# A change to a kernel

A Trainium2 kernel in raw Bass for eight cores. Each change is traced through the code before it is run; then its result is given, and at the end why.

## The inputs

From the reference program:

~~~python
D_MODEL = 1024
BATCH = 16
SEQ = 256
DEPTH = 1
DEC_BATCH = 4
DEC_SEQ = 1024
PAST_LEN = 256
GRID_W = 64
HEAD_DIM = 64
N_Q_HEADS = 8
N_KV_HEADS = 2
GQA_GROUP = N_Q_HEADS // N_KV_HEADS
Q_W = N_Q_HEADS * HEAD_DIM
KV_W = N_KV_HEADS * HEAD_DIM
LRU_W = 512
LRU_BLOCKS = 8
LRU_BW = LRU_W // LRU_BLOCKS
LRU_C = 8.0
CONV_W = 4
MIX_W = Q_W + LRU_W
IN_W = Q_W + 2 * KV_W + 2 * LRU_W
D_FF = 4 * D_MODEL
WINDOW = 128
BLK = 128
ROT_HALF = HEAD_DIM // 2
N_FREQ = ROT_HALF // 2
ROPE_THETA = 10000.0
NORM_EPS = 1e-6
NEG_INF = -1e30
def setup_inputs(seed: int = 0) -> dict:
    key = jax.random.key(seed)
    ks = jax.random.split(key, 32)
    n = jax.random.normal
    f32 = jnp.float32
    u = jax.random.uniform(ks[20], (DEPTH, 2, LRU_W), f32, minval=0.9, maxval=0.999)
    s = u ** (1.0 / LRU_C)
    lam = jnp.log(s) - jnp.log1p(-s)
    return {
        "x_prompt": n(ks[0], (BATCH, SEQ, D_MODEL), f32),
        "x_sample": n(ks[1], (DEC_BATCH, DEC_SEQ, D_MODEL), f32),
        "c": n(ks[2], (DEC_BATCH, D_MODEL), f32),
        "cache_k": n(ks[3], (DEC_BATCH, DEPTH, PAST_LEN, N_KV_HEADS, HEAD_DIM), f32),
        "cache_v": n(ks[4], (DEC_BATCH, DEPTH, PAST_LEN, N_KV_HEADS, HEAD_DIM), f32),
        "state_lru": n(ks[5], (DEC_BATCH, DEPTH, 2, LRU_W), f32),
        "c_ctx": n(ks[6], (D_MODEL,), f32),
        "mod_w": n(ks[7], (DEPTH, D_MODEL, 6 * D_MODEL), f32) * (0.5 * D_MODEL ** -0.5),
        "mod_b": n(ks[8], (DEPTH, 6 * D_MODEL), f32) * 0.02,
        "g_pre_mix": 1.0 + 0.05 * n(ks[9], (DEPTH, D_MODEL), f32),
        "g_post_mix": 1.0 + 0.05 * n(ks[10], (DEPTH, D_MODEL), f32),
        "g_pre_mlp": 1.0 + 0.05 * n(ks[11], (DEPTH, D_MODEL), f32),
        "g_post_mlp": 1.0 + 0.05 * n(ks[12], (DEPTH, D_MODEL), f32),
        "w_in": n(ks[13], (DEPTH, D_MODEL, IN_W), f32) * D_MODEL ** -0.5,
        "w_out": n(ks[14], (DEPTH, MIX_W, D_MODEL), f32) * MIX_W ** -0.5,
        "attn_sink": 0.5 * n(ks[15], (DEPTH, N_Q_HEADS), f32),
        "conv_w": n(ks[16], (DEPTH, CONV_W, LRU_W), f32) * CONV_W ** -0.5,
        "conv_b": 0.02 * n(ks[17], (DEPTH, LRU_W), f32),
        "lru_w_r": n(ks[18], (DEPTH, 2, LRU_BLOCKS, LRU_BW, LRU_BW), f32) * LRU_BW ** -0.5,
        "lru_b_r": 0.02 * n(ks[19], (DEPTH, 2, LRU_W), f32),
        "lru_w_i": n(ks[21], (DEPTH, 2, LRU_BLOCKS, LRU_BW, LRU_BW), f32) * LRU_BW ** -0.5,
        "lru_b_i": 0.02 * n(ks[22], (DEPTH, 2, LRU_W), f32),
        "lru_lam": lam,
        "mlp_w_up": n(ks[23], (DEPTH, D_MODEL, D_FF), f32) * D_MODEL ** -0.5,
        "mlp_w_down": n(ks[24], (DEPTH, D_FF, D_MODEL), f32) * D_FF ** -0.5,
    }
~~~

## The kernel

This version passes the check below. Parts that the changes do not touch are left out, as marked.

~~~python
import numpy as np
from contextlib import ExitStack
import concourse.bass as bass
import concourse.mybir as mybir
from concourse.bass_utils import run_bass_kernel_spmd
F32 = mybir.dt.float32
BF16 = mybir.dt.bfloat16
AF = mybir.ActivationFunctionType
ALU = mybir.AluOpType
D = 1024
NT = 1024
NTT = 8
DFF = 4096
V_CONVW = 0
V_CONVB = 16
V_BR = 20
V_BI = 28
V_LAM = 36
V_H0 = 44
V_FLAG = 52
V_CTXB = 53
V_C1 = 54
V_MB = 64
V_GP = 80
NVEC = 88
V_HC1 = 88
V_HBR = 96
V_HBI = 104
NVEC2 = 112
MOD = {4: ("gate", 0), 5: ("gate", 1), 6: ("shift", 0), 7: ("shift", 1), 8: ("scale", 0), 9: ("scale", 1), 10: ("gate", 0), 11: ("gate", 1)}
MOD_BUF = [0, 1, 2, 3, 4, 5, 6, 5, 6, 5, 6, 5]
MODW_USE = [1, 1, 1, 1, 1, 1, 1, 2, 2, 3, 3, 4]
MB_IDX = {4: 0, 5: 1, 8: 2, 9: 3, 10: 4, 11: 5}
UNITS = []
for _i in range(8):
# ... lines 36 to 40 left out
NU = len(UNITS)
FIRST = [min(k for k, u in enumerate(UNITS) if u[0] == m) for m in range(16)]
LAST = [max(k for k, u in enumerate(UNITS) if u[0] == m) for m in range(16)]
NPT = 10
PV_AT = {LAST[m] + 2 + c: (m, c) for m in range(16) for c in range(4)}
NORM_AT = {LAST[m] + 7: m for m in range(16)}
MIXT_AT = {LAST[2 * i + 1] + 9: i for i in range(8)}
MIXC_AT = {LAST[2 * i + 1] + 10: i for i in range(8)}
NSTEP = NU + 12
LRU_AT = {"gate0": 0, "gate1": 2, "gate2": 4, "gate3": 6, "a": 8, "a2": 9, "sqrt": 11, "ux": 12, "u": 14, "scan0": 16, "scan1": 18, "sum": 19,
          "lx0": 1, "lx1": 5, "edges": 7, "conv0": 8, "tap0": 10, "tap1": 13, "tap2": 17, "xcb": 18}
STEPS = [[] for _ in range(NSTEP)]
# ... lines 53 to 56 left out
                STEPS[20 * (_c - 1) + 4 + _off].append((_what, _c + 1))
        else:
            STEPS[20 * (_c - 1) + 4 + _off].append((_what, _c))
RP_AT = {1: 5, 3: 6, 5: 7, 7: 8, 9: 9}
MOD_AT = {6: 4, 10: 5, 22: 6, 28: 7, 36: 8, 42: 9, 50: 10, 56: 11}
PRE = [("lx", n) for n in range(4)] + [("lg", m) for m in range(4)]
for _m in range(4, 8):
    PRE += [("gate", 2 * _m - 8), ("gate", 2 * _m - 7), ("lg", _m)]
PRE += [("rp", j) for j in range(5)] + [("kv", t) for t in range(8)]
GEN = []
for _t in range(NSTEP):
    for _what, _c in STEPS[_t]:
        if _what[:4] == "gate":
            GEN += [("gate", 8 * _c + 2 * int(_what[4])), ("gate", 8 * _c + 2 * int(_what[4]) + 1)]
        if _what in ("lx0", "lx1"):
            GEN.append(("lx", 2 * _c + int(_what[2])))
    if _t in RP_AT:
        GEN.append(("rp", RP_AT[_t]))
    if _t in MOD_AT:
        GEN.append(("mod", MOD_AT[_t]))
BANK = {use: k % 8 for k, use in enumerate(PRE)}
BANK.update({use: 6 + k % 2 for k, use in enumerate(GEN)})
BEFORE = {b: a for a, b in zip(PRE, PRE[8:])}
BEFORE.update({b: a for a, b in zip(GEN, GEN[2:])})
UPS = [(4 * pc + cc, th) for pc in range(8) for th in range(2) for cc in range(4)]
def build():
    nc = bass.Bass("TRN2", target_bir_lowering=False)
    def din(name, shape, dt=F32):
        return nc.dram_tensor(name, list(shape), dt, kind="ExternalInput").ap()
    def dout(name, shape, dt=F32):
        return nc.dram_tensor(name, list(shape), dt, kind="ExternalOutput").ap()
# ... lines 88 to 95 left out
    wlg_d = din("w_lg_p", [128, 8 * 512])
# ... lines 97 to 107 left out
    gatew_d = din("gatew", [128, 16 * 128])
# ... lines 109 to 112 left out
    x1s_d = nc.dram_tensor("x1_scratch", [NT, D], F32).ap()
    cv_src = cv_d.rearrange("(b p) n -> p b n", p=128)
    with ExitStack() as stack:
        def sb(name, shape, dt):
            return stack.enter_context(nc.sbuf_tensor(name, list(shape), dt))
        def sem(name):
            return stack.enter_context(nc.semaphore(name))
        def sems(name, n):
            return [sem("%s%d" % (name, i)) for i in range(n)]
        XA = sb("XA", [128, 16384], F32)
        XB = sb("XB", [128, 16384], F32)
        RC = sb("RC", [128, 8, 1024], BF16)
        RD = sb("RD", [128, 8, 1024], BF16)
        RF = sb("RF", [128, 4, 1024], F32)
        STG = sb("STG", [128, 4, 1024], F32)
        HB = sb("HB", [128, 2, 1024], BF16)
        ident = sb("identb", [128, 128], BF16)
        identf = sb("identf", [128, 128], F32)
        gatew = sb("gatew_s", [128, 16, 128], BF16)
# ... lines 132 to 139 left out
        DEN = sb("den", [128, 2, 4], F32)
        RI = sb("ri", [128, 2, 4], F32)
        FS = sb("FS", [128, 32], F32)
        PS = [stack.enter_context(nc.psum_tensor("ps%d" % i, [128, 1024], F32)) for i in range(4)]
        def bank(b):
            return PS[b // 2][:, (b % 2) * 512:(b % 2) * 512 + 512]
        def carve(region, off_b, nbytes, dt, pattern=None, **kw):
            ap = region[:, off_b // 4:(off_b + nbytes) // 4]
            if dt != F32:
                ap = ap.bitcast(dt)
            if pattern:
                ap = ap.rearrange(pattern, **kw)
            return ap
        wlx = carve(XA, 0, 8192, BF16, "p (k n) -> p k n", k=8)
        wlg = carve(XA, 8192, 8192, BF16, "p (k n) -> p k n", k=8)
# ... lines 155 to 161 left out
        MBR = [MBR0[:, :], carve(XA, 63488, 2048, F32)]
        actT = XA[:, :].bitcast(BF16).rearrange("p (c n) -> p c n", c=32)
        LXB = [carve(XB, i * 4160, 4144, F32, "p (s n) -> p s n", s=4) for i in range(2)]
        XC = [carve(XB, 8320, 4096, F32), STG[:, 3, :]]
        XCB = [carve(XB, 12416, 2048, BF16), HB[:, 0, :]]
# ... lines 167 to 169 left out
        HS = [carve(XB, 26752 + i * 4096, 4096, F32) for i in range(2)]
        GLG = carve(XB, 34944, 8192, BF16, "p (c n) -> p c n", c=4)
        kT = carve(XB, 43136, 2560, BF16)
        V = carve(XB, 45696, 2600, BF16, "p (b g n) -> p b g n", b=10, g=2)
        KVS = [carve(XB, 48320 + 1024 * t, 1024, F32) for t in range(8)]
        RPC = [carve(XA, 8192 + 4096 * i, 2048, F32) for i in range(2)] + [carve(XA, 28672, 2048, F32)]
        RPS = [carve(XA, 10240 + 4096 * i, 2048, F32) for i in range(2)] + [carve(XA, 30720, 2048, F32)]
        PT = [carve(XB, 56512 + 1024 * i, 1024, BF16) for i in range(8)] + [carve(XA, 59904 + 1024 * i, 1024, BF16) for i in range(2)]
        wdn = XB[:, :].bitcast(BF16).rearrange("p (c n) -> p c n", c=32)
        RDH = [RD[:, 4 * i:4 * i + 4, :].rearrange("p a n -> p (a n)") for i in range(2)]
        A32 = carve(XA, 32768, 8192, BF16)
        A48 = carve(XA, 49152, 8192, BF16)
        STG23 = STG[:, 2:4, :].bitcast(BF16).rearrange("p a n -> p (a n)")
        MODW = [carve(XB, i * 8192, 8192, BF16) for i in range(4)] + [RDH[0], A32, A48]
        hT = RC
        h2T = RC
        mixT = RD
        XS = [STG[:, i, :] for i in range(4)] + [RF[:, i, :] for i in range(4)]
        WUP = [A48, A32, STG23, RDH[0], RDH[1], STG23, RDH[0], RDH[1]]
        gg1, gs2, shift2, gg2 = (RF[:, i, :] for i in range(4))
        MOD_DST = {4: gg1, 5: gg1, 6: shift2, 7: shift2, 8: gs2, 9: gs2, 10: gg2, 11: gg2}
        ckst = HB[:, 0, :].bitcast(F32)
        X1 = [carve(XA, 4096 * t, 4096, F32) for t in range(4)] + [carve(XB, 49152 + 4096 * t, 4096, F32) for t in range(4)]
        ET = [carve(XA, 40960 + 4096 * t, 4096, F32) for t in range(2)]
        EU = [STG[:, 0, :], STG[:, 1, :]]
        RL = [STG[:, i // 2, (i % 2) * 512:(i % 2) * 512 + 512] for i in range(4)]
        EJ = carve(XA, 57344, 2048, BF16)
        MIXS = [HB[:, 1, 512 * i:512 * i + 512] for i in range(2)]
        FST = HB[:, 1, :].bitcast(F32)[0:32, 0:128]
        fl = vecs[:, V_FLAG:V_FLAG + 1]
        def vcol(n):
            return vecs[:, n:n + 1]
        d_vecs, d_cvs, d_ident, d_identf, d_sinks, d_rope = (sem(n) for n in ("d_vecs", "d_cvs", "d_ident", "d_identf", "d_sinks", "d_rope"))
        d_masks, d_gatew, d_wkv, d_wq, d_wlx, d_wlg, d_wout, d_cv, d_ck = (sem(n) for n in ("d_masks", "d_gatew", "d_wkv", "d_wq", "d_wlx", "d_wlg", "d_wout", "d_cv", "d_ck"))
        d_modw, d_gb, d_mbr = sems("d_modw", 7), sem("d_gb"), sems("d_mbr", 2)
        d_xa, d_kvo, d_xe, d_x1s = sems("d_xa", 2), sem("d_kvo"), sems("d_xe", 2), sems("d_x1s", 8)
        d_wup, d_wdn, d_xg, d_y = sems("d_wup", 8), sem("d_wdn"), sems("d_xg", 2), sems("d_y", 2)
        d_nst = sem("d_nst")
        silu_ok, silub_ok, gemc_ok, modc_ok, gemv_ok, modadd, mod_ok = (sem(n) for n in ("silu_ok", "silub_ok", "gemc_ok", "modc_ok", "gemv_ok", "modadd", "mod_ok"))
        lam_ok, vec_ok, sinke_ok, vones_ok, ckt_ok, kctx_ok = (sem(n) for n in ("lam_ok", "vec_ok", "sinke_ok", "vones_ok", "ckt_ok", "kctx_ok"))
        a_sq, a_ln, a_rstd, a_xs, a_tr, a_hTa, a_hTd = (sem(n) for n in ("a_sq", "a_ln", "a_rstd", "a_xs", "a_tr", "a_hTa", "a_hTd"))
        kv_mm, kv_cp, v_cp, rp_mm, rp_rd, rp_s, rp_out, lg_mm, glg_ok = (sem(n) for n in ("kv_mm", "kv_cp", "v_cp", "rp_mm", "rp_rd", "rp_s", "rp_out", "lg_mm", "glg_ok"))
        s_ok, p_ok, pv_ok, den_ok, rec_ok, mixa_ok, mixt_ok, mixc_ok = (sem(n) for n in ("s_ok", "p_ok", "pv_ok", "den_ok", "rec_ok", "mixa_ok", "mixt_ok", "mixc_ok"))
        lx_mm, lx_cp, lx_edge, conv0, conv, xcb_ok, gate_mm, tanh_ok, aexp, a2_ok, sqrt_ok, usx_ok, u_ok, hs_ok, fs_ok, hsum, mixl_ok, lx_edge2 = (
            sem(n) for n in ("lx_mm", "lx_cp", "lx_edge", "conv0", "conv", "xcb_ok", "gate_mm", "tanh_ok", "aexp", "a2_ok", "sqrt_ok", "usx_ok", "u_ok", "hs_ok", "fs_ok", "hsum", "mixl_ok", "lx_edge2"))
# ... lines 215 to 218 left out
        def pe_gemc(pe, n):
            pe.wait_ge(d_modw[n], 16)
            wt = MODW[n].rearrange("p (k n) -> p k n", k=8)
            for j in range(4):
                for k in range(8):
                    ins = pe.matmul(bank(7)[:, 4 * n + j:4 * n + j + 1], lhsT=wt[:, k, j * 128:(j + 1) * 128], rhs=siluT[:, k:k + 1], start=k == 0, stop=k == 7)
            ins.then_inc(gemc_ok, 1)
        def pe_gemv(pe, n, b):
            pe.wait_ge(d_modw[MOD_BUF[n]], 16 * MODW_USE[n])
            wt = MODW[MOD_BUF[n]].rearrange("p (k n) -> p k n", k=8)
            for k in range(8):
                ins = pe.matmul(bank(b), lhsT=siluB[:, k, :], rhs=wt[:, k, :], start=k == 0, stop=k == 7)
            ins.then_inc(gemv_ok, 1)
        def pe_before(pe, use):
            before = BEFORE.get(use)
            if before is None:
                return
            kind, n = before
            if kind == "lx":
                pe.wait_ge(lx_cp, n + 1)
            elif kind == "gate":
                pe.wait_ge(tanh_ok, n + 1)
            elif kind == "mod":
                pe.wait_ge(modadd, n - 3)
            elif kind == "rp":
                pe.wait_ge(rp_rd, 2 * n + 2)
            elif kind == "lg":
                pe.wait_ge(glg_ok, n + 1)
            elif kind == "kv":
                pe.wait_ge(kv_cp, n + 1)
        def pe_xT(pe, q):
            g, k = q // 8, q % 8
            if k == 0:
                pe.wait_ge(a_xs, 4 * g + 4)
            if q >= 7:
                done = q - 7
                pe.wait_ge(a_hTd if done % 2 else a_hTa, done // 2 + 1)
            for t in range(4):
                ins = pe.transpose(out=bank(q % 7)[:, t * 128:(t + 1) * 128], in_=XS[4 * g + t][:, k * 128:(k + 1) * 128], identity=identf[:])
            ins.then_inc(a_tr, 1)
        def pe_proj(pe, out, wt, col, th, done):
            for k in range(8):
                ins = pe.matmul(out, lhsT=wt[:, k, col:col + 128], rhs=hT[:, k, th * 512:(th + 1) * 512], start=k == 0, stop=k == 7)
            ins.then_inc(done, 1)
        def pe_rp(pe, j):
            th, jj = j // 5, j % 5
            b = BANK[("rp", j)]
            pe_before(pe, ("rp", j))
            if jj == 0:
                pe_proj(pe, bank(b), wkv, 0, th, rp_mm)
            else:
                pe_proj(pe, bank(b), wq, (jj - 1) * 128, th, rp_mm)
        def pe_lx(pe, c, th):
            pe_before(pe, ("lx", 2 * c + th))
            pe_proj(pe, bank(BANK[("lx", 2 * c + th)]), wlx, c * 128, th, lx_mm)
        def pe_lg(pe, m):
            pe_before(pe, ("lg", m))
            pe_proj(pe, bank(BANK[("lg", m)]), wlg, (m // 2) * 128, m % 2, lg_mm)
        def pe_gates(pe, c, r):
            gi, th = r // 2, r % 2
            if r == 0:
                pe.wait_ge(xcb_ok, c + 1)
            for dd in range(2):
                use = ("gate", 8 * c + 2 * r + dd)
                pe_before(pe, use)
                pe.matmul(bank(BANK[use]), lhsT=gatew[:, (gi * 2 + dd) * 4 + c, :], rhs=XCB[c % 2][:, th * 512:(th + 1) * 512], start=True, stop=True).then_inc(gate_mm, 1)
        def pe_S(pe, k):
            m, col, slot, ctx = UNITS[k]
            i, g = m // 2, m % 2
            if k >= 3:
                pe.wait_ge(p_ok, k - 2)
            out = bank(k % 3).rearrange("p (c n) -> p c n", c=4)
            ins = pe.matmul(out, lhsT=kT[g * 64:(g + 1) * 64, col:col + 128], rhs=qT[g * 64:(g + 1) * 64, :, i * 128:(i + 1) * 128], start=True, stop=slot is None)
            if slot is not None:
                mk = masks[:, (i % 2) * 2 + slot, :].unsqueeze(1).broadcast_to([128, 4, 128])
                ins = pe.matmul(out, lhsT=ident[:], rhs=mk, start=False, stop=True)
            ins.then_inc(s_ok, 1)
        def pe_PV(pe, m, c):
            g = m % 2
            if c == 0:
                pe.wait_ge(p_ok, LAST[m] + 1)
                if m >= 2:
                    pe.wait_ge(mixa_ok, m - 1)
            for k in range(FIRST[m], LAST[m] + 1):
                vb = UNITS[k][1] // 128
                ins = pe.matmul(bank(3 + g)[:, c * 65:c * 65 + 65], lhsT=PT[k % NPT][:, c * 128:(c + 1) * 128], rhs=V[:, vb, g, :], start=k == FIRST[m], stop=k == LAST[m])
            ins.then_inc(pv_ok, 1)
        def pe_mixT(pe, i):
            pe.wait_ge(mixa_ok, 2 * i + 2)
            if i >= 1:
                pe.wait_ge(mixc_ok, i)
            bb = bank(5).bitcast(BF16)
            for c in range(4):
                ins = pe.transpose(out=bb[:, c * 128:(c + 1) * 128], in_=MIXS[i % 2][:, c * 128:(c + 1) * 128], identity=ident[:])
            ins.then_inc(mixt_ok, 1)
        def tensor_program(pe):
# ... lines 315 to 328 left out
            pe.wait_ge(d_wlx, 16)
            for n in range(4):
                pe_lx(pe, n // 2, n % 2)
            pe.wait_ge(d_wlg, 16)
            for m in range(8):
                if m == 4:
                    pe.wait_ge(d_gatew, 16)
                if m >= 4:
                    pe_gates(pe, 0, m - 4)
                pe_lg(pe, m)
            pe.wait_ge(d_wkv, 16)
            pe.wait_ge(d_wq, 16)
            for j in range(5):
# ... lines 342 to 344 left out
                for k in range(8):
                    ins = pe.matmul(bank(BANK[("kv", t)])[:, 0:256], lhsT=hT[:, k, t * 128:(t + 1) * 128], rhs=wkv[:, k, 0:256], start=k == 0, stop=k == 7)
                ins.then_inc(kv_mm, 1)
            pe.wait_ge(d_ident, 16)
            pe.wait_ge(d_masks, 16)
            pe.wait_ge(glg_ok, 8)
            pe.wait_ge(rp_out, 5)
            pe.wait_ge(silub_ok, 8)
            pe.wait_ge(v_cp, 8)
            pe.wait_ge(kv_cp, 8)
            pe.wait_ge(d_cv, 32)
            pe.wait_ge(vones_ok, 1)
            pe_S(pe, 0)
            pe_S(pe, 1)
            for t in range(NSTEP):
                if t + 2 == FIRST[6]:
                    pe.wait_ge(rp_out, 6)
                if t + 2 == FIRST[8]:
                    pe.wait_ge(rp_out, 10)
                if t + 2 < NU:
                    pe_S(pe, t + 2)
                for what, c in STEPS[t]:
                    if what[:4] == "gate":
                        pe_gates(pe, c, int(what[4]))
                    if what in ("lx0", "lx1"):
                        pe_lx(pe, c, int(what[2]))
                if t in RP_AT:
                    pe_rp(pe, RP_AT[t])
                if t in MOD_AT:
                    pe_before(pe, ("mod", MOD_AT[t]))
                    pe_gemv(pe, MOD_AT[t], BANK[("mod", MOD_AT[t])])
# ... lines 376 to 430 left out
        def act_exp(act, k):
            m, col, slot, ctx = UNITS[k]
            act.wait_ge(s_ok, k + 1)
            if k >= NPT:
                act.wait_ge(pv_ok, 4 * (UNITS[k - NPT][0] + 1))
            act.activation(out=PT[k % NPT], in_=bank(k % 3), func=AF.Exp, scale=0.125, bias=vcol(V_CTXB) if ctx else 0.0).then_inc(p_ok, 1)
        def act_mixc(act, i):
            act.wait_ge(mixt_ok, i + 1)
            act.activation(out=mixT[:, 0:4, i * 128:(i + 1) * 128], in_=bank(5).bitcast(BF16)[:, 0:512].rearrange("p (c n) -> p c n", c=4), func=AF.Copy).then_inc(mixc_ok, 1)
        def act_lxcp(act, c, th):
            act.wait_ge(lx_mm, 2 * c + th + 1)
            if c >= 2:
                act.wait_ge(conv, 3 * (c - 1))
            act.activation(out=LXB[c % 2][:, 2 * th:2 * th + 2, 2:258], in_=bank(BANK[("lx", 2 * c + th)]).rearrange("p (s n) -> p s n", s=2), func=AF.Copy).then_inc(lx_cp, 1)
        def act_lru(act, c, r):
            if r < 4:
                gi, th = r // 2, r % 2
                if c >= 1 and th == 0:
                    act.wait_ge(u_ok, 2 * c)
                    if gi == 1:
                        act.wait_ge(hs_ok, 2 * c)
                for dd in range(2):
                    n = 8 * c + 2 * r + dd
                    act.wait_ge(gate_mm, n + 1)
                    dst = (T1 if gi == 0 else T3)[dd]
                    act.activation(out=dst[:, th * 512:(th + 1) * 512], in_=bank(BANK[("gate", n)]), func=AF.Tanh, scale=0.5,
                                   bias=vcol((V_HBR if gi == 0 else V_HBI) + dd * 4 + c)).then_inc(tanh_ok, 1)
            if r == 4:
                act.wait_ge(tanh_ok, 8 * c + 4)
                for dd in range(2):
                    act.activation(out=T2[dd], in_=T1[dd], func=AF.Exp, scale=vcol(V_HC1 + dd * 4 + c), bias=vcol(V_HC1 + dd * 4 + c)).then_inc(aexp, 1)
            if r == 5:
                for dd in range(2):
                    act.wait_ge(a2_ok, 2 * c + dd + 1)
                    act.activation(out=T1[dd], in_=T1[dd], func=AF.Sqrt, scale=-0.25, bias=0.25).then_inc(sqrt_ok, 1)
        def scalar_program(act):
# ... lines 467 to 488 left out
            for q in range(0, 16, 2):
                g, k = q // 8, q % 8
                act.wait_ge(a_tr, q + 1)
                act.activation(out=hT[:, k, g * 512:(g + 1) * 512], in_=bank(q % 7), func=AF.Identity, scale=modc[:, 8 + k:9 + k], bias=modc[:, k:k + 1]).then_inc(a_hTa, 1)
            act.wait_ge(gemc_ok, 4)
            act.wait_ge(vec_ok, 2)
            for n in range(4):
                act_lxcp(act, n // 2, n % 2)
            for m in range(8):
                if m >= 4:
                    act_lru(act, 0, m - 4)
                act.wait_ge(lg_mm, m + 1)
                act.activation(out=GLG[:, m // 2, (m % 2) * 512:(m % 2) * 512 + 512], in_=bank(BANK[("lg", m)]), func=AF.Gelu).then_inc(glg_ok, 1)
            act_lru(act, 0, 4)
            act_lru(act, 0, 5)
            act.wait_ge(vones_ok, 1)
            for t in range(NTT):
                act.wait_ge(kv_mm, t + 1)
                act.activation(out=V[:, t, :, 0:64], in_=bank(BANK[("kv", t)])[:, 128:256].rearrange("p (g n) -> p g n", g=2), func=AF.Copy).then_inc(v_cp, 1)
                act.activation(out=KVS[t], in_=bank(BANK[("kv", t)])[:, 0:256], func=AF.Copy).then_inc(kv_cp, 1)
            act.wait_ge(d_sinks, 16)
            act.activation(out=sinks[:], in_=sinks[:], func=AF.Exp).then_inc(sinke_ok, 1)
            for t in range(NSTEP):
                if t < NU:
                    act_exp(act, t)
                if t in MIXC_AT:
                    act.wait_ge(gemv_ok, 1)
                    act_mixc(act, MIXC_AT[t])
                for what, c in STEPS[t]:
# ... lines 518 to 587 left out
        def dve_norm(dve, m):
            i, g = m // 2, m % 2
            o = bank(3 + g)[:, 0:260].rearrange("p (j n) -> p j n", j=4)
            dve.wait_ge(pv_ok, 4 * m + 4)
            dve.tensor_tensor(out=DEN[:, g, :].unsqueeze(2), in0=o[:, :, 64:65], in1=sinks[:, 4 * g:4 * g + 4].unsqueeze(2), op=ALU.add).then_inc(den_ok, 1)
            dve.wait_ge(den_ok, m + 1)
            dve.reciprocal(out=RI[:, g, :], in_=DEN[:, g, :]).then_inc(rec_ok, 1)
            dve.wait_ge(rec_ok, m + 1)
            if i >= 2:
                dve.wait_ge(mixt_ok, i - 1)
            dve.tensor_tensor(out=MIXS[i % 2].rearrange("p (j n) -> p j n", j=4)[:, :, g * 64:(g + 1) * 64], in0=o[:, :, 0:64],
                              in1=RI[:, g, :].unsqueeze(2).broadcast_to([128, 4, 64]), op=ALU.mult).then_inc(mixa_ok, 1)
        def dve_rope(dve, j):
            th = j // 5
            b = BANK[("rp", j)]
            dve.wait_ge(rp_mm, j + 1)
            if j >= 3:
                dve.wait_ge(rp_out, j - 2)
            m = j % 3
            dve.stream_shuffle(out=RPS[m], in_=bank(b), mask=[(lane + 16) % 32 for lane in range(32)]).then_inc(rp_rd, 1)
            dve.tensor_tensor(out=RPC[m], in0=bank(b), in1=ropeC[:, th * 512:(th + 1) * 512], op=ALU.mult).then_inc(rp_rd, 1)
        def dve_edges(dve, c):
            lxb = LXB[c % 2]
            dve.wait_ge(lx_cp, 2 * c + 2)
            dve.memset(lxb[:, 0:1, 0:2], 0.0)
            dve.memset(lxb[:, 3:4, 258:259], 0.0)
            dve.tensor_scalar(out=lxb[:, 1:4, 0:2], in0=lxb[:, 0:3, 256:258], scalar1=fl, scalar2=None, op0=ALU.mult)
            dve.tensor_scalar(out=lxb[:, 0:3, 258:259], in0=lxb[:, 1:4, 2:3], scalar1=fl, scalar2=None, op0=ALU.mult).then_inc(lx_edge, 1)
        def dve_conv(dve, c, n):
            j = (0, 1, 3)[n]
            xc3 = XC[c % 2].rearrange("p (s n) -> p s n", s=4)
            if n == 0:
                dve.wait_ge(conv0, c + 1)
                dve.wait_ge(lx_edge, c + 1)
            else:
                dve.wait_ge(conv, 3 * c + n)
            dve.scalar_tensor_tensor(out=xc3, in0=LXB[c % 2][:, :, j:j + 256], scalar=vcol(V_CONVW + j * 4 + c), in1=xc3, op0=ALU.mult, op1=ALU.add).then_inc(conv, 1)
        def dve_lru(dve, c, r):
            if r == 4:
                for dd in range(2):
                    dve.wait_ge(aexp, 2 * c + dd + 1)
                    dve.tensor_tensor(out=T1[dd], in0=T2[dd], in1=T2[dd], op=ALU.mult).then_inc(a2_ok, 1)
            if r == 5:
                for dd in range(2):
                    dve.wait_ge(sqrt_ok, 2 * c + dd + 1)
                    dve.tensor_tensor(out=T1[dd], in0=T1[dd], in1=XC[c % 2], op=ALU.mult).then_inc(usx_ok, 1)
            if r == 6:
                for dd in range(2):
                    dve.wait_ge(usx_ok, 2 * c + dd + 1)
                    dve.scalar_tensor_tensor(out=T3[dd], in0=T3[dd], scalar=1.0, in1=T1[dd], op0=ALU.add, op1=ALU.mult).then_inc(u_ok, 1)
                a3 = [T2[dd].rearrange("p (s n) -> p s n", s=4) for dd in range(2)]
                dve.tensor_scalar(out=a3[0][:, 1:4, 0:1], in0=a3[0][:, 1:4, 0:1], scalar1=fl, scalar2=None, op0=ALU.mult).then_inc(lx_edge2, 1)
                dve.tensor_scalar(out=a3[1][:, 0:3, 255:256], in0=a3[1][:, 0:3, 255:256], scalar1=fl, scalar2=None, op0=ALU.mult).then_inc(lx_edge2, 1)
            if r in (7, 8):
                dd = r - 7
                vb = dd * 4 + c
                h0 = vcol(V_H0 + vb)
                hs = HS[dd]
                fs3 = FS[:, :].rearrange("p (s q) -> p s q", s=4)[:, :, vb:vb + 1]
                dve.wait_ge(u_ok, 2 * c + dd + 1)
                dve.wait_ge(lx_edge2, 2 * c + dd + 1)
                if c >= 1:
                    dve.wait_ge(mixl_ok, c)
                if dd == 0:
                    dve.tensor_tensor_scan(out=hs, data0=T2[0], data1=T3[0], initial=h0, op0=ALU.mult, op1=ALU.add).then_inc(hs_ok, 1)
                else:
                    dve.tensor_tensor_scan(out=hs[:, ::-1], data0=T2[1][:, ::-1], data1=T3[1][:, ::-1], initial=h0, op0=ALU.mult, op1=ALU.add).then_inc(hs_ok, 1)
                dve.wait_ge(hs_ok, 2 * c + dd + 1)
                at = 255 if dd == 0 else 0
                dve.tensor_copy(out=fs3, in_=hs.rearrange("p (s n) -> p s n", s=4)[:, :, at:at + 1]).then_inc(fs_ok, 1)
        def vector_program(dve):
# ... lines 659 to 674 left out
                dve.tensor_scalar(out=hT[:, k, g * 512:(g + 1) * 512], in0=bank(q % 7), scalar1=modc[:, 8 + k:9 + k], scalar2=modc[:, k:k + 1], op0=ALU.mult, op1=ALU.add).then_inc(a_hTd, 1)
            dve.wait_ge(d_rope, 32)
            dve_edges(dve, 0)
            for n in range(3):
                dve_conv(dve, 0, n)
            dve_edges(dve, 1)
            for n in range(3):
                dve_conv(dve, 1, n)
            dve.wait_ge(lg_mm, 8)
            dve_rope(dve, 0)
            dve_lru(dve, 0, 4)
            dve_rope(dve, 1)
            dve_rope(dve, 2)
            dve_lru(dve, 0, 5)
            dve_rope(dve, 3)
            dve_rope(dve, 4)
            dve_lru(dve, 0, 6)
            dve_lru(dve, 0, 7)
            dve_lru(dve, 0, 8)
            dve.wait_ge(sinke_ok, 1)
            for t in range(NSTEP):
                if t in RP_AT:
                    dve_rope(dve, RP_AT[t])
                if t in NORM_AT:
                    dve_norm(dve, NORM_AT[t])
                if t in MOD_AT:
                    if MOD_AT[t] == 4:
                        dve.wait_ge(d_gb, 64)
                    dve_mod(dve, MOD_AT[t], BANK[("mod", MOD_AT[t])])
                for what, c in STEPS[t]:
# ... lines 705 to 749 left out
        def pool_modw(pool, n):
            pool.dma_start(out=MODW[MOD_BUF[n]], in_=modw_d[n]).then_inc(d_modw[MOD_BUF[n]], 16)
        def pool_wup(pool, pc):
            pool.dma_start(out=WUP[pc], in_=wup_d[pc]).then_inc(d_wup[pc], 16)
        def pool_wdn(pool, q):
            pool.dma_start(out=wdn[:, q * 4:(q + 1) * 4, :].rearrange("p c n -> p (c n)"), in_=wdn_d[:, q * 4096:(q + 1) * 4096]).then_inc(d_wdn, 16)
        def pool_rope(pool, j):
            th, jj = j // 5, j % 5
            pool.wait_ge(rp_rd, 2 * j + 2)
            m = j % 3
            pool.tensor_tensor(out=RPS[m], in0=RPS[m], in1=ropeS[:, th * 512:(th + 1) * 512], op=ALU.mult).then_inc(rp_s, 1)
            pool.wait_ge(rp_s, j + 1)
            dst = kT[:, th * 512:(th + 1) * 512] if jj == 0 else qT[:, jj - 1, th * 512:(th + 1) * 512]
            pool.tensor_tensor(out=dst, in0=RPC[m], in1=RPS[m], op=ALU.add).then_inc(rp_out, 1)
        def pool_xcb(pool, c):
            pool.wait_ge(conv, 3 * c + 3)
            if c >= 2:
                pool.wait_ge(gate_mm, 8 * (c - 1))
            pool.tensor_copy(out=XCB[c % 2], in_=XC[c % 2]).then_inc(xcb_ok, 1)
        def pool_conv0(pool, c):
            pool.wait_ge(lx_cp, 2 * c + 2)
            if c >= 2:
                pool.wait_ge(usx_ok, 2 * (c - 1))
                pool.wait_ge(xcb_ok, c - 1)
            pool.tensor_scalar(out=XC[c % 2].rearrange("p (s n) -> p s n", s=4), in0=LXB[c % 2][:, :, 2:258], scalar1=vcol(V_CONVW + 8 + c), scalar2=vcol(V_CONVB + c),
                               op0=ALU.mult, op1=ALU.add).then_inc(conv0, 1)
        def pool_sum(pool, c):
            pool.wait_ge(fs_ok, 2 * c + 2)
            pool.tensor_tensor(out=HS[0], in0=HS[0], in1=HS[1], op=ALU.add).then_inc(hsum, 1)
            pool.wait_ge(hsum, c + 1)
            pool.tensor_tensor(out=mixT[:, 4 + c, :], in0=HS[0], in1=GLG[:, c, :], op=ALU.mult).then_inc(mixl_ok, 1)
        def gpsimd_program(pool):
            pool.wait_ge(d_xa[1], 16)
            for n in range(4):
                pool_modw(pool, n)
            pool.dma_start(out=wlx.rearrange("p k n -> p (k n)"), in_=wlx_d).then_inc(d_wlx, 16)
            pool.dma_start(out=wlg.rearrange("p k n -> p (k n)"), in_=wlg_d).then_inc(d_wlg, 16)
            pool.dma_start(out=gatew[:], in_=gatew_d.rearrange("p (m n) -> p m n", m=16)).then_inc(d_gatew, 16)
            pool.dma_start(out=wkv.rearrange("p k n -> p (k n)"), in_=wkv_d).then_inc(d_wkv, 16)
            pool.dma_start(out=wq.rearrange("p k n -> p (k n)"), in_=wq_d).then_inc(d_wq, 16)
            pool.dma_start(out=masks, in_=mask_d.rearrange("p (m n) -> p m n", m=4)).then_inc(d_masks, 16)
            pool.dma_start(out=ident[:], in_=ident_d).then_inc(d_ident, 16)
            pool.wait_ge(vones_ok, 1)
            for g in range(2):
# ... lines 794 to 797 left out
            pool.wait_ge(d_rope, 32)
            pool_conv0(pool, 0)
            pool_conv0(pool, 1)
            pool_xcb(pool, 0)
            pool_xcb(pool, 1)
            for j in range(5):
                pool_rope(pool, j)
            pool_sum(pool, 0)
            for t in range(NSTEP):
                if t in RP_AT:
                    pool_rope(pool, RP_AT[t])
                for what, c in STEPS[t]:
                    if what == "conv0":
                        pool_conv0(pool, c)
                    if what == "xcb":
                        pool_xcb(pool, c)
                    if what == "sum":
                        pool_sum(pool, c)
                if t == 11:
                    pool.wait_ge(rp_out, 10)
                    pool_modw(pool, 6)
                    pool.wait_ge(gemv_ok, 2)
                    pool_modw(pool, 7)
                if t == 13:
                    pool.wait_ge(kv_mm, 8)
                    pool.wait_ge(rp_mm, 10)
                    pool.dma_start(out=wout.rearrange("p k n -> p (k n)"), in_=wout_d).then_inc(d_wout, 16)
                if t - 1 in MOD_AT and 6 <= MOD_AT[t - 1] < 10:
                    pool.wait_ge(gemv_ok, MOD_AT[t - 1] - 3)
                    pool_modw(pool, MOD_AT[t - 1] + 2)
                if t == 51:
                    pool.wait_ge(gemv_ok, 7)
                    pool_wup(pool, 0)
                if t == 57:
                    pool.wait_ge(gemv_ok, 8)
                    pool_wup(pool, 1)
            pool.wait_ge(mixl_ok, 4)
# ... lines 835 to 854 left out
        def sp_mbr(sp, n):
            u = MB_IDX[n]
            if u >= 2:
                sp.wait_ge(mod_ok, u - 1)
            sp.dma_start(out=MBR[u % 2], in_=modb_d[0:1, n * 512:(n + 1) * 512].broadcast_to([128, 512])).then_inc(d_mbr[u % 2], 16)
        def sync_program(sp):
# ... lines 861 to 885 left out
            sp.wait_ge(rp_out, 10)
            sp.dma_start(out=XA[:, 0:4096], in_=x_d[:, 0:4096]).then_inc(d_xe[0], 16)
            for n in (10, 11):
                sp_mbr(sp, n)
            sp.wait_ge(mixa_ok, 16)
            sp.wait_ge(mixl_ok, 4)
            sp.dma_start(out=XB[:, 12288:16384], in_=x_d[:, 4096:8192]).then_inc(d_xe[1], 16)
            sp.wait_ge(fst_cp, 1)
            sp.dma_start(out=nst_d, in_=FST).then_inc(d_nst, 16)
            for t in range(NTT):
# ... lines 896 to 914 left out
            def _(e):
                tensor_program(e)
            @block.scalar
            def _(e):
                scalar_program(e)
            @block.vector
            def _(e):
                vector_program(e)
            @block.gpsimd
            def _(e):
                gpsimd_program(e)
            @block.sync
            def _(e):
                sync_program(e)
    return nc
N_Q_HEADS = 8
HEAD_DIM = 64
# ... lines 932 to 941 left out
    def parts(w, cols):
        return np.ascontiguousarray(w[:, cols].reshape(-1, 128, len(cols)).transpose(1, 0, 2).reshape(128, -1))
# ... lines 944 to 955 left out
    def pl(v):
        return np.asarray(v, f32).reshape(4, 128).T
# ... lines 958 to 969 left out
    gatew = np.zeros((128, 16, 128), f32)
# ... lines 971 to 976 left out
    gatew = gatew.reshape(128, 16 * 128)
# ... lines 978 to 1017 left out
    for core in range(8):
# ... lines 1019 to 1043 left out
_CACHE = {}
# ... lines 1045 to 1058 left out
~~~

## The check

Each version is built for the chip and then run in the instruction-level simulator with its race detector on. The run must end, and the outputs must be finite and agree with the reference within bounds. A version can fail by a data race, a semaphore race, a deadlock, NaN or inf, wrong values, a read of memory that it has not written, or a refusal by the build. The simulator fills memory that was never written with NaN and refuses most reads of bytes that still belong to an earlier tile.

## Change 1, to the kernel above

~~~diff
--- before.py
+++ after.py
@@ -28,8 +28,8 @@
 V_HBI = 104
 NVEC2 = 112
 MOD = {4: ("gate", 0), 5: ("gate", 1), 6: ("shift", 0), 7: ("shift", 1), 8: ("scale", 0), 9: ("scale", 1), 10: ("gate", 0), 11: ("gate", 1)}
-MOD_BUF = [0, 1, 2, 3, 4, 5, 6, 5, 6, 5, 6, 5]
-MODW_USE = [1, 1, 1, 1, 1, 1, 1, 2, 2, 3, 3, 4]
+MOD_BUF = [0, 1, 2, 3, 4, 5, 6, 7, 5, 6, 7, 5]
+MODW_USE = [1, 1, 1, 1, 1, 1, 1, 1, 2, 2, 2, 3]
 MB_IDX = {4: 0, 5: 1, 8: 2, 9: 3, 10: 4, 11: 5}
 UNITS = []
 for _i in range(8):
@@ -57,12 +57,12 @@
                 STEPS[20 * (_c - 1) + 4 + _off].append((_what, _c + 1))
         else:
             STEPS[20 * (_c - 1) + 4 + _off].append((_what, _c))
-RP_AT = {1: 5, 3: 6, 5: 7, 7: 8, 9: 9}
-MOD_AT = {6: 4, 10: 5, 22: 6, 28: 7, 36: 8, 42: 9, 50: 10, 56: 11}
-PRE = [("lx", n) for n in range(4)] + [("lg", m) for m in range(4)]
-for _m in range(4, 8):
-    PRE += [("gate", 2 * _m - 8), ("gate", 2 * _m - 7), ("lg", _m)]
-PRE += [("rp", j) for j in range(5)] + [("kv", t) for t in range(8)]
+MOD_AT = {2: 4, 4: 5, 20: 6, 26: 7, 34: 8, 40: 9, 48: 10, 54: 11}
+PRE = [("lx", n) for n in range(4)] + [("rp", j) for j in range(5)] + [("kv", t) for t in range(8)] + [("gate", n) for n in range(8)]
+for _m in range(8):
+    PRE.append(("lg", _m))
+    if _m < 5:
+        PRE.append(("rp", 5 + _m))
 GEN = []
 for _t in range(NSTEP):
     for _what, _c in STEPS[_t]:
@@ -70,10 +70,9 @@
             GEN += [("gate", 8 * _c + 2 * int(_what[4])), ("gate", 8 * _c + 2 * int(_what[4]) + 1)]
         if _what in ("lx0", "lx1"):
             GEN.append(("lx", 2 * _c + int(_what[2])))
-    if _t in RP_AT:
-        GEN.append(("rp", RP_AT[_t]))
     if _t in MOD_AT:
         GEN.append(("mod", MOD_AT[_t]))
+S_BANK = [0, 1, 2, 5]
 BANK = {use: k % 8 for k, use in enumerate(PRE)}
 BANK.update({use: 6 + k % 2 for k, use in enumerate(GEN)})
 BEFORE = {b: a for a, b in zip(PRE, PRE[8:])}
@@ -172,15 +171,15 @@
         kT = carve(XB, 43136, 2560, BF16)
         V = carve(XB, 45696, 2600, BF16, "p (b g n) -> p b g n", b=10, g=2)
         KVS = [carve(XB, 48320 + 1024 * t, 1024, F32) for t in range(8)]
-        RPC = [carve(XA, 8192 + 4096 * i, 2048, F32) for i in range(2)] + [carve(XA, 28672, 2048, F32)]
-        RPS = [carve(XA, 10240 + 4096 * i, 2048, F32) for i in range(2)] + [carve(XA, 30720, 2048, F32)]
+        RPC = [carve(XB, 56512 + 4096 * i, 2048, F32) for i in range(2)] + [carve(XA, 28672, 2048, F32)]
+        RPS = [carve(XB, 58560 + 4096 * i, 2048, F32) for i in range(2)] + [carve(XA, 30720, 2048, F32)]
         PT = [carve(XB, 56512 + 1024 * i, 1024, BF16) for i in range(8)] + [carve(XA, 59904 + 1024 * i, 1024, BF16) for i in range(2)]
         wdn = XB[:, :].bitcast(BF16).rearrange("p (c n) -> p c n", c=32)
         RDH = [RD[:, 4 * i:4 * i + 4, :].rearrange("p a n -> p (a n)") for i in range(2)]
         A32 = carve(XA, 32768, 8192, BF16)
         A48 = carve(XA, 49152, 8192, BF16)
         STG23 = STG[:, 2:4, :].bitcast(BF16).rearrange("p a n -> p (a n)")
-        MODW = [carve(XB, i * 8192, 8192, BF16) for i in range(4)] + [RDH[0], A32, A48]
+        MODW = [carve(XB, i * 8192, 8192, BF16) for i in range(4)] + [RDH[0], A32, A48, carve(XB, 48320, 8192, BF16)]
         hT = RC
         h2T = RC
         mixT = RD
@@ -201,7 +200,7 @@
             return vecs[:, n:n + 1]
         d_vecs, d_cvs, d_ident, d_identf, d_sinks, d_rope = (sem(n) for n in ("d_vecs", "d_cvs", "d_ident", "d_identf", "d_sinks", "d_rope"))
         d_masks, d_gatew, d_wkv, d_wq, d_wlx, d_wlg, d_wout, d_cv, d_ck = (sem(n) for n in ("d_masks", "d_gatew", "d_wkv", "d_wq", "d_wlx", "d_wlg", "d_wout", "d_cv", "d_ck"))
-        d_modw, d_gb, d_mbr = sems("d_modw", 7), sem("d_gb"), sems("d_mbr", 2)
+        d_modw, d_gb, d_mbr = sems("d_modw", 8), sem("d_gb"), sems("d_mbr", 2)
         d_xa, d_kvo, d_xe, d_x1s = sems("d_xa", 2), sem("d_kvo"), sems("d_xe", 2), sems("d_x1s", 8)
         d_wup, d_wdn, d_xg, d_y = sems("d_wup", 8), sem("d_wdn"), sems("d_xg", 2), sems("d_y", 2)
         d_nst = sem("d_nst")
@@ -285,29 +284,29 @@
         def pe_S(pe, k):
             m, col, slot, ctx = UNITS[k]
             i, g = m // 2, m % 2
-            if k >= 3:
-                pe.wait_ge(p_ok, k - 2)
-            out = bank(k % 3).rearrange("p (c n) -> p c n", c=4)
+            if k >= 4:
+                pe.wait_ge(p_ok, k - 3)
+            out = bank(S_BANK[k % 4]).rearrange("p (c n) -> p c n", c=4)
             ins = pe.matmul(out, lhsT=kT[g * 64:(g + 1) * 64, col:col + 128], rhs=qT[g * 64:(g + 1) * 64, :, i * 128:(i + 1) * 128], start=True, stop=slot is None)
             if slot is not None:
                 mk = masks[:, (i % 2) * 2 + slot, :].unsqueeze(1).broadcast_to([128, 4, 128])
                 ins = pe.matmul(out, lhsT=ident[:], rhs=mk, start=False, stop=True)
             ins.then_inc(s_ok, 1)
         def pe_PV(pe, m, c):
-            g = m % 2
+            i, g = m // 2, m % 2
             if c == 0:
                 pe.wait_ge(p_ok, LAST[m] + 1)
                 if m >= 2:
                     pe.wait_ge(mixa_ok, m - 1)
+                if m >= 3 and g == 1:
+                    pe.wait_ge(mixc_ok, i)
             for k in range(FIRST[m], LAST[m] + 1):
                 vb = UNITS[k][1] // 128
                 ins = pe.matmul(bank(3 + g)[:, c * 65:c * 65 + 65], lhsT=PT[k % NPT][:, c * 128:(c + 1) * 128], rhs=V[:, vb, g, :], start=k == FIRST[m], stop=k == LAST[m])
             ins.then_inc(pv_ok, 1)
         def pe_mixT(pe, i):
             pe.wait_ge(mixa_ok, 2 * i + 2)
-            if i >= 1:
-                pe.wait_ge(mixc_ok, i)
-            bb = bank(5).bitcast(BF16)
+            bb = bank(4).bitcast(BF16)
             for c in range(4):
                 ins = pe.transpose(out=bb[:, c * 128:(c + 1) * 128], in_=MIXS[i % 2][:, c * 128:(c + 1) * 128], identity=ident[:])
             ins.then_inc(mixt_ok, 1)
@@ -329,13 +328,6 @@
             pe.wait_ge(d_wlx, 16)
             for n in range(4):
                 pe_lx(pe, n // 2, n % 2)
-            pe.wait_ge(d_wlg, 16)
-            for m in range(8):
-                if m == 4:
-                    pe.wait_ge(d_gatew, 16)
-                if m >= 4:
-                    pe_gates(pe, 0, m - 4)
-                pe_lg(pe, m)
             pe.wait_ge(d_wkv, 16)
             pe.wait_ge(d_wq, 16)
             for j in range(5):
@@ -345,31 +337,33 @@
                 for k in range(8):
                     ins = pe.matmul(bank(BANK[("kv", t)])[:, 0:256], lhsT=hT[:, k, t * 128:(t + 1) * 128], rhs=wkv[:, k, 0:256], start=k == 0, stop=k == 7)
                 ins.then_inc(kv_mm, 1)
+            pe.wait_ge(d_gatew, 16)
+            for r in range(4):
+                pe_gates(pe, 0, r)
+            pe.wait_ge(d_wlg, 16)
+            for m in range(8):
+                pe_lg(pe, m)
+                if m < 5:
+                    pe_rp(pe, 5 + m)
             pe.wait_ge(d_ident, 16)
             pe.wait_ge(d_masks, 16)
             pe.wait_ge(glg_ok, 8)
-            pe.wait_ge(rp_out, 5)
+            pe.wait_ge(rp_out, 10)
             pe.wait_ge(silub_ok, 8)
             pe.wait_ge(v_cp, 8)
             pe.wait_ge(kv_cp, 8)
             pe.wait_ge(d_cv, 32)
             pe.wait_ge(vones_ok, 1)
-            pe_S(pe, 0)
-            pe_S(pe, 1)
+            for k in range(3):
+                pe_S(pe, k)
             for t in range(NSTEP):
-                if t + 2 == FIRST[6]:
-                    pe.wait_ge(rp_out, 6)
-                if t + 2 == FIRST[8]:
-                    pe.wait_ge(rp_out, 10)
-                if t + 2 < NU:
-                    pe_S(pe, t + 2)
+                if t + 3 < NU:
+                    pe_S(pe, t + 3)
                 for what, c in STEPS[t]:
                     if what[:4] == "gate":
                         pe_gates(pe, c, int(what[4]))
                     if what in ("lx0", "lx1"):
                         pe_lx(pe, c, int(what[2]))
-                if t in RP_AT:
-                    pe_rp(pe, RP_AT[t])
                 if t in MOD_AT:
                     pe_before(pe, ("mod", MOD_AT[t]))
                     pe_gemv(pe, MOD_AT[t], BANK[("mod", MOD_AT[t])])
@@ -433,15 +427,18 @@
             act.wait_ge(s_ok, k + 1)
             if k >= NPT:
                 act.wait_ge(pv_ok, 4 * (UNITS[k - NPT][0] + 1))
-            act.activation(out=PT[k % NPT], in_=bank(k % 3), func=AF.Exp, scale=0.125, bias=vcol(V_CTXB) if ctx else 0.0).then_inc(p_ok, 1)
+            act.activation(out=PT[k % NPT], in_=bank(S_BANK[k % 4]), func=AF.Exp, scale=0.125, bias=vcol(V_CTXB) if ctx else 0.0).then_inc(p_ok, 1)
         def act_mixc(act, i):
             act.wait_ge(mixt_ok, i + 1)
-            act.activation(out=mixT[:, 0:4, i * 128:(i + 1) * 128], in_=bank(5).bitcast(BF16)[:, 0:512].rearrange("p (c n) -> p c n", c=4), func=AF.Copy).then_inc(mixc_ok, 1)
+            act.activation(out=mixT[:, 0:4, i * 128:(i + 1) * 128], in_=bank(4).bitcast(BF16)[:, 0:512].rearrange("p (c n) -> p c n", c=4), func=AF.Copy).then_inc(mixc_ok, 1)
         def act_lxcp(act, c, th):
             act.wait_ge(lx_mm, 2 * c + th + 1)
             if c >= 2:
                 act.wait_ge(conv, 3 * (c - 1))
             act.activation(out=LXB[c % 2][:, 2 * th:2 * th + 2, 2:258], in_=bank(BANK[("lx", 2 * c + th)]).rearrange("p (s n) -> p s n", s=2), func=AF.Copy).then_inc(lx_cp, 1)
+        def act_xcb(act, c):
+            act.wait_ge(conv, 3 * c + 3)
+            act.activation(out=XCB[c % 2], in_=XC[c % 2], func=AF.Copy).then_inc(xcb_ok, 1)
         def act_lru(act, c, r):
             if r < 4:
                 gi, th = r // 2, r % 2
@@ -494,20 +491,23 @@
             act.wait_ge(vec_ok, 2)
             for n in range(4):
                 act_lxcp(act, n // 2, n % 2)
-            for m in range(8):
-                if m >= 4:
-                    act_lru(act, 0, m - 4)
-                act.wait_ge(lg_mm, m + 1)
-                act.activation(out=GLG[:, m // 2, (m % 2) * 512:(m % 2) * 512 + 512], in_=bank(BANK[("lg", m)]), func=AF.Gelu).then_inc(glg_ok, 1)
-            act_lru(act, 0, 4)
-            act_lru(act, 0, 5)
+            act_xcb(act, 0)
             act.wait_ge(vones_ok, 1)
             for t in range(NTT):
                 act.wait_ge(kv_mm, t + 1)
                 act.activation(out=V[:, t, :, 0:64], in_=bank(BANK[("kv", t)])[:, 128:256].rearrange("p (g n) -> p g n", g=2), func=AF.Copy).then_inc(v_cp, 1)
                 act.activation(out=KVS[t], in_=bank(BANK[("kv", t)])[:, 0:256], func=AF.Copy).then_inc(kv_cp, 1)
+            for r in range(4):
+                act_lru(act, 0, r)
+            act_xcb(act, 1)
+            act_lru(act, 0, 4)
+            act_lru(act, 0, 5)
+            for m in range(8):
+                act.wait_ge(lg_mm, m + 1)
+                act.activation(out=GLG[:, m // 2, (m % 2) * 512:(m % 2) * 512 + 512], in_=bank(BANK[("lg", m)]), func=AF.Gelu).then_inc(glg_ok, 1)
             act.wait_ge(d_sinks, 16)
             act.activation(out=sinks[:], in_=sinks[:], func=AF.Exp).then_inc(sinke_ok, 1)
+            act.wait_ge(rp_out, 10)
             for t in range(NSTEP):
                 if t < NU:
                     act_exp(act, t)
@@ -675,26 +675,26 @@
                 dve.tensor_scalar(out=hT[:, k, g * 512:(g + 1) * 512], in0=bank(q % 7), scalar1=modc[:, 8 + k:9 + k], scalar2=modc[:, k:k + 1], op0=ALU.mult, op1=ALU.add).then_inc(a_hTd, 1)
             dve.wait_ge(d_rope, 32)
             dve_edges(dve, 0)
+            dve_rope(dve, 0)
             for n in range(3):
                 dve_conv(dve, 0, n)
+            for j in range(1, 5):
+                dve_rope(dve, j)
             dve_edges(dve, 1)
             for n in range(3):
                 dve_conv(dve, 1, n)
-            dve.wait_ge(lg_mm, 8)
-            dve_rope(dve, 0)
+            dve_rope(dve, 5)
+            dve_rope(dve, 6)
             dve_lru(dve, 0, 4)
-            dve_rope(dve, 1)
-            dve_rope(dve, 2)
+            dve_rope(dve, 7)
+            dve_rope(dve, 8)
             dve_lru(dve, 0, 5)
-            dve_rope(dve, 3)
-            dve_rope(dve, 4)
+            dve_rope(dve, 9)
             dve_lru(dve, 0, 6)
             dve_lru(dve, 0, 7)
             dve_lru(dve, 0, 8)
             dve.wait_ge(sinke_ok, 1)
             for t in range(NSTEP):
-                if t in RP_AT:
-                    dve_rope(dve, RP_AT[t])
                 if t in NORM_AT:
                     dve_norm(dve, NORM_AT[t])
                 if t in MOD_AT:
@@ -763,8 +763,8 @@
             pool.tensor_tensor(out=dst, in0=RPC[m], in1=RPS[m], op=ALU.add).then_inc(rp_out, 1)
         def pool_xcb(pool, c):
             pool.wait_ge(conv, 3 * c + 3)
-            if c >= 2:
-                pool.wait_ge(gate_mm, 8 * (c - 1))
+            pool.wait_ge(gate_mm, 8 * (c - 1))
+            pool.wait_ge(xcb_ok, c)
             pool.tensor_copy(out=XCB[c % 2], in_=XC[c % 2]).then_inc(xcb_ok, 1)
         def pool_conv0(pool, c):
             pool.wait_ge(lx_cp, 2 * c + 2)
@@ -783,10 +783,10 @@
             for n in range(4):
                 pool_modw(pool, n)
             pool.dma_start(out=wlx.rearrange("p k n -> p (k n)"), in_=wlx_d).then_inc(d_wlx, 16)
-            pool.dma_start(out=wlg.rearrange("p k n -> p (k n)"), in_=wlg_d).then_inc(d_wlg, 16)
-            pool.dma_start(out=gatew[:], in_=gatew_d.rearrange("p (m n) -> p m n", m=16)).then_inc(d_gatew, 16)
             pool.dma_start(out=wkv.rearrange("p k n -> p (k n)"), in_=wkv_d).then_inc(d_wkv, 16)
             pool.dma_start(out=wq.rearrange("p k n -> p (k n)"), in_=wq_d).then_inc(d_wq, 16)
+            pool.dma_start(out=gatew[:], in_=gatew_d.rearrange("p (m n) -> p m n", m=16)).then_inc(d_gatew, 16)
+            pool.dma_start(out=wlg.rearrange("p k n -> p (k n)"), in_=wlg_d).then_inc(d_wlg, 16)
             pool.dma_start(out=masks, in_=mask_d.rearrange("p (m n) -> p m n", m=4)).then_inc(d_masks, 16)
             pool.dma_start(out=ident[:], in_=ident_d).then_inc(d_ident, 16)
             pool.wait_ge(vones_ok, 1)
@@ -798,14 +798,10 @@
             pool.wait_ge(d_rope, 32)
             pool_conv0(pool, 0)
             pool_conv0(pool, 1)
-            pool_xcb(pool, 0)
-            pool_xcb(pool, 1)
-            for j in range(5):
+            for j in range(10):
                 pool_rope(pool, j)
             pool_sum(pool, 0)
             for t in range(NSTEP):
-                if t in RP_AT:
-                    pool_rope(pool, RP_AT[t])
                 for what, c in STEPS[t]:
                     if what == "conv0":
                         pool_conv0(pool, c)
@@ -813,22 +809,30 @@
                         pool_xcb(pool, c)
                     if what == "sum":
                         pool_sum(pool, c)
-                if t == 11:
+                if t == 0:
                     pool.wait_ge(rp_out, 10)
                     pool_modw(pool, 6)
+                    pool.wait_ge(d_kvo, 64)
+                    pool_modw(pool, 7)
+                if t == 5:
                     pool.wait_ge(gemv_ok, 2)
-                    pool_modw(pool, 7)
-                if t == 13:
+                    pool_modw(pool, 8)
                     pool.wait_ge(kv_mm, 8)
                     pool.wait_ge(rp_mm, 10)
                     pool.dma_start(out=wout.rearrange("p k n -> p (k n)"), in_=wout_d).then_inc(d_wout, 16)
-                if t - 1 in MOD_AT and 6 <= MOD_AT[t - 1] < 10:
-                    pool.wait_ge(gemv_ok, MOD_AT[t - 1] - 3)
-                    pool_modw(pool, MOD_AT[t - 1] + 2)
-                if t == 51:
-                    pool.wait_ge(gemv_ok, 7)
+                if t == 21:
+                    pool.wait_ge(gemv_ok, 3)
+                    pool_modw(pool, 9)
+                if t == 27:
+                    pool.wait_ge(gemv_ok, 4)
+                    pool_modw(pool, 10)
+                if t == 35:
+                    pool.wait_ge(gemv_ok, 5)
+                    pool_modw(pool, 11)
+                if t == 41:
+                    pool.wait_ge(gemv_ok, 6)
                     pool_wup(pool, 0)
-                if t == 57:
+                if t == 55:
                     pool.wait_ge(gemv_ok, 8)
                     pool_wup(pool, 1)
             pool.wait_ge(mixl_ok, 4)
@@ -889,6 +893,7 @@
                 sp_mbr(sp, n)
             sp.wait_ge(mixa_ok, 16)
             sp.wait_ge(mixl_ok, 4)
+            sp.wait_ge(gemv_ok, 8)
             sp.dma_start(out=XB[:, 12288:16384], in_=x_d[:, 4096:8192]).then_inc(d_xe[1], 16)
             sp.wait_ge(fst_cp, 1)
             sp.dma_start(out=nst_d, in_=FST).then_inc(d_nst, 16)
~~~

### Trace

1. Hunks in order.
 - `MOD_BUF`/`MODW_USE`: the mod weights rotate over buffers 4 to 7.
 - `RP_AT` is removed, `MOD_AT` moves earlier, and `PRE` becomes lx, rp0-4, kv, gate0-7, then lg interleaved with rp5-9. `GEN` loses rp. `S_BANK` is [0,1,2,5].
 - `RPC`/`RPS` slots 0 and 1 move to XB 56512..64704. `MODW[7]` is XB 48320..56512, with `d_modw` at 8 semaphores.
 - pe_S uses four banks. pe_PV gains a `mixc_ok` wait. mixT moves to bank 4.
 - The PE prologue is reordered, and S runs three units ahead.
 - ACT: exp and mixc change banks, `act_xcb` is new, GELU moves after `act_lru(act, 0, 5)`, and a `rp_out` 10 wait is added.
 - DVE: ropes are interleaved with conv, and the `lg_mm` 8 wait goes.
 - Pool: new xcb waits, weight DMA order, ten ropes up front, and a new mod/wout/wup timetable.
 - SP: a `gemv_ok` 8 wait before the XB load.

2. Buffer rotation. n=4..11 use buffers 4,5,6,7,5,6,7,5 and uses 1,1,1,1,2,2,2,3, which matches `MODW_USE`. Reloads: n=8 waits `gemv_ok` 2 (n=5 done), n=9 waits 3, n=10 waits 4, n=11 waits 5. `WUP[0]` on A48 waits 6 (n=9), and `WUP[1]` on A32 waits 8 (n=11). Each wait names the last reader of its buffer.

3. `PRE` banks. Indices: lx 0-3, rp0-4 at 4-8, kv 9-16, gates 17-24, then lg0 25, rp5 26, lg1 27, rp6 28, lg2 29, rp7 30, lg3 31, rp8 32, lg4 33, rp9 34, lg5 35, lg6 36, lg7 37. PE issues in that order. Predecessors: rp4 after lx0, kv0 after lx1, kv3 after rp0, gate0 after kv0, lg0 after gate0, rp8 after gate7, lg4 after lg0, rp9 after rp5, lg5 after lg1. A gate waits `kv_cp`, which ACT raises after its V copy from the same bank; the Trainium skill's PSUM page states that ScalarE's queue is strict FIFO. No bank is reused unguarded.

4. Does the prologue deadlock? rope3 needs `rp_out` 1, and Pool reaches rope0 after two conv0, which need only `lx_cp` 4. `act_xcb(0)` needs `conv` 3, and DVE has only rope0 before it. `act_xcb(1)` needs `conv` 6, after rope4 and edges1. ACT's r=5 needs `a2_ok` 2, from DVE r=4 after rope6; rp6 waits only for gate3. rope9 needs rp9, behind lg4, which waits `glg_ok` 1; that GELU follows `act_lru(0,5)`, whose `a2_ok` came before rope7. No cycle.

5. `xcb_ok` now has two incrementing engines. ACT makes counts 1 and 2; Pool's c=2 first does `pool.wait_ge(xcb_ok, c)`, so count 3 follows. XCB[0] is overwritten at c=2 after `gate_mm` 8. XCB[1] shares HB[:, 0, :] with `ckst`, whose transposes are in left-out lines, so that point stays open.

6. Rope buffers against PT. PT[0..7] covers exactly 56512..64704, the new RPC/RPS slots. ACT's first exp follows `act.wait_ge(rp_out, 10)`, and each `rp_out` follows Pool's read. Within the ropes, `rp_out` j-2 frees slot j%3. Ordered.

7. MODW[7] over KVS: Pool waits `d_kvo` 64. The number of output DMAs on `d_kvo` is in left-out sync lines, so whether 64 means all of them cannot be settled. The later XB load over these bytes waits `gemv_ok` 8.

8. Bank 4 shared by PV g=1 and mixT. mixT(i) waits `mixa_ok` 2i+2, so norm 2i+1 has read bank 4. PV 3 waits `mixc_ok` 1, PV 9 waits 4, PV 15 waits 7, so the transposes have been copied out. The removed mixT wait is implied through PV 2i+1 and its norm. Could PV come ahead of mixT on PE? PV_AT keys are distinct only with at least 4 units per m, giving LAST[2i+3]+2 >= LAST[2i+1]+10, later than mixT at +9. Bank 5 for S: k=3 follows `glg_ok` 8 (lg7), and k=4 onwards waits `p_ok` k-3. Closed.

9. GEN start: off 0 of c=1 falls at t=4, so GEN begins mod4, gate8, gate9, mod5. gate9 waits `modadd` 1, and mod5 waits `tanh_ok` 9. Neither needs a later PE instruction.

10. The wout DMA at t=5 follows `rp_out` 10 on Pool's own queue, `kv_mm` 8 and `rp_mm` 10. wout's address is left out; if it spans only wkv, wq and rope slot 2, these waits suffice.

11. The GELU move needs its consumer checked. `pool_sum(pool, 0)` runs `in0=HS[0], in1=GLG[:, c, :]`, reading all 1024 columns of GLG chunk 0. Its writers are GELU m=0 (columns 0..511) and m=1 (512..1023). Its waits are `fs_ok` 2 and `hsum` 1; none names `glg_ok`. Before the change all eight GELUs preceded `act_lru(act, 0, 4)` on ACT, so `aexp` carried their order through DVE to `fs_ok`. Now both GELUs follow `sqrt_ok` 2, so that chain carries neither.

12. Does another chain order them? Before `fs_ok` 2, DVE runs rope9, which waits `rp_mm` 10. On PE, rp9 follows lg4, which waits `glg_ok` 1. That orders m=0. For m=1, `glg_ok` 2 is first awaited by lg5 (index 35), issued after rp9 (index 34); rp9's own predecessor is rp5, a DVE wait. After rope9, DVE runs r=6, 7, 8 on `usx_ok`, `u_ok`, `lx_edge2` and `hs_ok`; the ACT events behind them end at `sqrt_ok` 2. `dve.wait_ge(sinke_ok, 1)` comes after r=8, too late for `fs_ok` 2.

13. Could Pool's left-out lines 794 to 797 hold the missing wait? They precede `pool_conv0(pool, 0)`. GELU m=1 follows the gate tanhs, which need `act_xcb(0)`, which needs conv c=0 and hence that conv0. A wait there for `glg_ok` 2 would never be met. The other waits Pool makes before sum(0) are `lx_cp`, `rp_rd` and `rp_s` counts; `rp_rd` 20 reaches ACT only through the same rp9. So ACT's write of GLG[:, 0, 512:1024] and Pool's read are unordered.

14. Other chunks: `pool_sum(1)` needs `fs_ok` 4, raised by DVE after `sinke_ok`, which ACT raises after all eight GELUs. Only chunk 0 is exposed.

15. Weighing. In time, GELU m=1 probably ends before the sum, since lg4, rp9, rope9 and the scans intervene, so wrong values are unlikely. The missing edge is there on every schedule, though, and a race detector that goes by semaphores should report it. Step 7's count and step 5's HB reuse rest on unseen lines and rank below. The forecast is a data race on GLG chunk 0 between the second GELU and Pool's first product.

Verdict before the run: it fails with a data race (chance of passing: 13 in 100).

### Result

The version failed with a data race.

~~~text
RaceCondition: Single-core race (core 0)
READ(XB) without proper synchronization with prior op WRITE(XB) which is Activation instruction #81, but this READ is only synchronized with Activation instructions through #80.
Prior Instruction I-2754 : ACT Activation out=[dt.bfloat16@XB_set+17984:[[32768, 128], [1, 512]]] in=[dt.float32@ps1_set+512:[[1024, 128], [1, 512]], 0, 1, 0] func=ActivationFunctionType.Gelu  update:S[glg_ok]++1
Current Instruction I-4179 :  PL TensorTensor out=[dt.bfloat16@RD_set+4096:[[8192, 128], [1, 1024]]] in=[dt.float32@XB_set+6688:[[16384, 128], [1, 1024]], dt.bfloat16@XB_set+17472:[[32768, 128], [1, 1024]]] op=AluOpType.mult  update:S[mixl_ok]++1
~~~

## Why change 1 failed

Another version passed the same check. Against the failing version:

~~~diff
--- before.py
+++ after.py
@@ -777,6 +777,7 @@
             pool.wait_ge(fs_ok, 2 * c + 2)
             pool.tensor_tensor(out=HS[0], in0=HS[0], in1=HS[1], op=ALU.add).then_inc(hsum, 1)
             pool.wait_ge(hsum, c + 1)
+            pool.wait_ge(glg_ok, 8)
             pool.tensor_tensor(out=mixT[:, 4 + c, :], in0=HS[0], in1=GLG[:, c, :], op=ALU.mult).then_inc(mixl_ok, 1)
         def gpsimd_program(pool):
             pool.wait_ge(d_xa[1], 16)
~~~

`pool_sum(pool, 0)` multiplies `HS[0]` by `GLG[:, c, :]`, all 1024 columns of chunk 0. `pool.wait_ge(fs_ok, 2 * c + 2)` and the `hsum` wait are its only own waits; neither names `glg_ok`.

The message names the pair. I-2754 writes bf16 element 17984, which is 512 past GLG's base 34944/2 = 17472, from bank 3: the GELU of m=1 (lg1, `PRE` index 27). I-4179 is the Pool product. ACT is proved only through #80, the m=0 GELU: lg4 waits `glg_ok` 1, rp9 follows lg4, rope9 precedes the scans. `glg_ok` 2 is first awaited by lg5, issued after rp9.

In the passing kernel all eight GELUs stood before `act_lru(act, 0, 4)`, so `aexp` carried them through DVE to `fs_ok`. The change put them after `act_lru(act, 0, 5)`.

The repair's `pool.wait_ge(glg_ok, 8)` before the product supplies the missing edge and cures it. Deciding rule, from the code and message: a reader on another engine needs a semaphore count that covers the write. The Trainium skill's architecture page calls unsynchronised concurrent access a real hazard, so a chip could read an old GLG half; whether timing would expose it was not run.

The trace in hindsight. The forecast was right. Steps 11 and 12 decided it: GELU m=0 ordered through lg4 and rp9, m=1 not, exactly the message's #80 against #81.

Two lists are short. Step 4, "DVE has only rope0 before it": `dve_edges(dve, 0)` also precedes, on `lx_cp` 2. Step 13, "are `lx_cp`, `rp_rd` and `rp_s` counts": the printed Pool program also waits `d_xa[1]`, `vones_ok` and `d_rope`. Step 13's "only through the same rp9" also leaves out `dve_lru(dve, 0, 5)`, whose `sqrt_ok` waits stand before rope9 on DVE; those ACT events precede every GELU. Step 7's XB load starts at byte 12288 × 4 = 49152, so it does not cover the first 832 bytes of `MODW[7]`; `wdn` spans them, and the calls that load it are not printed. None of these alters the finding.

Steps 5, 7 and 10 left HB reuse, the `d_kvo` total and wout's address to left-out lines; steps 8 and 9 lean on unprinted `UNITS` and `STEPS` code. The repaired version keeps all these and passed, which settles them for the simulator only. Step 15's timing is a guess, not run.

To carry over. When a producer moves later in its engine's queue, check every consumer on another engine that was ordered only through a later instruction's semaphore, and trace each part of the buffer it reads to a count covering that part's write.
